# Gate-matrix phase: one-hot building, gate matmuls and interleaved expert-activation steps regrouped into a software pipeline

A Trainium2 kernel in Tile, reviewed for correctness before it was run.

## The reference

~~~python
import jax, jax.numpy as jnp
from jax import lax
import numpy as np
D_MODEL = 1024
BATCH = 1
SEQ = 512
DEPTH = 1
CHUNK = 64
EPS = 1e-6
LRU_WIDTH = D_MODEL
LRU_HEADS = 8
LRU_HEAD_DIM = LRU_WIDTH // LRU_HEADS
LRU_CONV = 4
LRU_C = 8.0
CONV_WIDTH = D_MODEL
CONV_GROUPS = 8
CONV_K = 3
N_BRANCHES = 2
IN_COLS = 2 * LRU_WIDTH + 3 * CONV_WIDTH + N_BRANCHES * D_MODEL
PEER_HEADS = 8
PEER_NKEYS = 128
PEER_N = PEER_NKEYS * PEER_NKEYS
PEER_DKEY = 256
PEER_HALF = PEER_DKEY // 2
PEER_TOPK = 16
PEER_BLOCK = 128
kernel_name = "hybrid_rglru_shortconv_peer"
def rmsnorm(x, g):
    xf = x.astype(jnp.float32)
    y = xf * lax.rsqrt(jnp.mean(xf * xf, axis=-1, keepdims=True) + EPS)
    return (y * g.astype(jnp.float32)).astype(x.dtype)
def causal_dwconv(x, w):
    k, c = w.shape
    return lax.conv_general_dilated(
        x, w[:, None, :].astype(x.dtype), window_strides=(1,), padding=[(k - 1, 0)],
        dimension_numbers=("NWC", "WIO", "NWC"), feature_group_count=c)
def rg_lru(x, w_a, b_a, w_x, b_x, lam):
    b, s, _ = x.shape
    xh = x.reshape(b, s, LRU_HEADS, LRU_HEAD_DIM)
    r = jax.nn.sigmoid(jnp.einsum("bshi,hij->bshj", xh, w_a).reshape(b, s, LRU_WIDTH) + b_a)
    i = jax.nn.sigmoid(jnp.einsum("bshi,hij->bshj", xh, w_x).reshape(b, s, LRU_WIDTH) + b_x)
    log_a = (-LRU_C * r.astype(jnp.float32)) * jax.nn.softplus(-lam.astype(jnp.float32))
    a = jnp.exp(log_a)
    mult = jnp.sqrt(-jnp.expm1(2.0 * log_a))
    u = mult * (i * x).astype(jnp.float32)
    def combine(left, right):
        a1, b1 = left
        a2, b2 = right
        return a1 * a2, a2 * b1 + b2
    _, h = lax.associative_scan(combine, (a, u), axis=1)
    return h.astype(x.dtype)
def token_mixers(xn, w_in, conv_a_w, conv_a_b, w_a, b_a, w_x, b_x, lam, conv_b_w, w_out):
    p = xn @ w_in
    splits = [LRU_WIDTH, 2 * LRU_WIDTH, 2 * LRU_WIDTH + CONV_WIDTH,
              2 * LRU_WIDTH + 2 * CONV_WIDTH, 2 * LRU_WIDTH + 3 * CONV_WIDTH,
              2 * LRU_WIDTH + 3 * CONV_WIDTH + D_MODEL]
    xa, ga, vb, bb, cb, ma, mb = jnp.split(p, splits, axis=-1)
    ya = rg_lru(causal_dwconv(xa, conv_a_w) + conv_a_b, w_a, b_a, w_x, b_x, lam) * jax.nn.gelu(ga)
    yb = bb * causal_dwconv(cb * vb, conv_b_w)
    merged = jax.nn.sigmoid(ma) * ya + jax.nn.sigmoid(mb) * yb
    return merged @ w_out
def peer(xn, w_q, sub_keys, u_tab, v_tab):
    b, s, d = xn.shape
    t = xn.reshape(-1, d)
    n_tok = t.shape[0]
    q = (t @ w_q).reshape(n_tok, PEER_HEADS, 2, PEER_HALF)
    sc = jnp.einsum("thpk,hpnk->thpn", q, sub_keys).astype(jnp.float32)
    s_top, i_top = lax.top_k(sc, PEER_TOPK)
    cand = s_top[:, :, 0, :, None] + s_top[:, :, 1, None, :]
    cand_idx = i_top[:, :, 0, :, None] * PEER_NKEYS + i_top[:, :, 1, None, :]
    kk = PEER_TOPK * PEER_TOPK
    best, pos = lax.top_k(cand.reshape(n_tok, PEER_HEADS, kk), PEER_TOPK)
    idx = jnp.take_along_axis(cand_idx.reshape(n_tok, PEER_HEADS, kk), pos, axis=-1)
    g = jax.nn.softmax(best, axis=-1).astype(xn.dtype)
    nb = n_tok // PEER_BLOCK
    def block(args):
        tb, ib, gb = args
        ue = u_tab[ib]
        act = jax.nn.gelu(jnp.einsum("phkd,pd->phk", ue, tb))
        ve = v_tab[ib]
        return jnp.einsum("phk,phkd->pd", gb * act, ve)
    out = lax.map(block, (t.reshape(nb, PEER_BLOCK, d),
                          idx.reshape(nb, PEER_BLOCK, PEER_HEADS, PEER_TOPK),
                          g.reshape(nb, PEER_BLOCK, PEER_HEADS, PEER_TOPK)))
    return out.reshape(b, s, d)
def setup_inputs(seed: int = 0) -> dict:
    key = jax.random.key(seed)
    ks = jax.random.split(key, 20)
    f = jnp.float32
    L = DEPTH
    def nrm(k, shape, scale):
        return jax.random.normal(k, shape, f) * scale
    x = nrm(ks[0], (BATCH, SEQ, D_MODEL), 1.0)
    norm1_g = 1.0 + nrm(ks[1], (L, D_MODEL), 0.02)
    w_in = nrm(ks[2], (L, D_MODEL, IN_COLS), D_MODEL ** -0.5)
    conv_a_w = nrm(ks[3], (L, LRU_CONV, LRU_WIDTH), LRU_CONV ** -0.5)
    conv_a_b = nrm(ks[4], (L, LRU_WIDTH), 0.01)
    w_a = nrm(ks[5], (L, LRU_HEADS, LRU_HEAD_DIM, LRU_HEAD_DIM), LRU_HEAD_DIM ** -0.5)
    b_a = nrm(ks[6], (L, LRU_WIDTH), 0.01)
    w_x = nrm(ks[7], (L, LRU_HEADS, LRU_HEAD_DIM, LRU_HEAD_DIM), LRU_HEAD_DIM ** -0.5)
    b_x = nrm(ks[8], (L, LRU_WIDTH), 0.01)
    a_init = jax.random.uniform(ks[9], (L, LRU_WIDTH), f, 0.9, 0.999)
    sig = a_init ** (1.0 / LRU_C)
    lru_lambda = jnp.log(sig) - jnp.log1p(-sig)
    conv_b_w = nrm(ks[10], (L, CONV_K, CONV_WIDTH), CONV_K ** -0.5)
    w_out = nrm(ks[11], (L, D_MODEL, D_MODEL), D_MODEL ** -0.5)
    norm2_g = 1.0 + nrm(ks[12], (L, D_MODEL), 0.02)
    peer_wq = nrm(ks[13], (L, D_MODEL, PEER_HEADS * PEER_DKEY), D_MODEL ** -0.5)
    peer_subkeys = nrm(ks[14], (L, PEER_HEADS, 2, PEER_NKEYS, PEER_HALF), PEER_HALF ** -0.5)
    peer_u = nrm(ks[15], (L, PEER_N, D_MODEL), D_MODEL ** -0.5)
    peer_v = nrm(ks[16], (L, PEER_N, D_MODEL), PEER_HEADS ** -0.5)
    final_g = 1.0 + nrm(ks[17], (D_MODEL,), 0.02)
    return {"x": x, "norm1_g": norm1_g, "w_in": w_in, "conv_a_w": conv_a_w, "conv_a_b": conv_a_b,
            "w_a": w_a, "b_a": b_a, "w_x": w_x, "b_x": b_x, "lru_lambda": lru_lambda,
            "conv_b_w": conv_b_w, "w_out": w_out, "norm2_g": norm2_g, "peer_wq": peer_wq,
            "peer_subkeys": peer_subkeys, "peer_u": peer_u, "peer_v": peer_v, "final_g": final_g}
def reference(x, norm1_g, w_in, conv_a_w, conv_a_b, w_a, b_a, w_x, b_x, lru_lambda,
              conv_b_w, w_out, norm2_g, peer_wq, peer_subkeys, peer_u, peer_v, final_g):
    h = x
    for l in range(DEPTH):
        xn = rmsnorm(h, norm1_g[l])
        h = h + token_mixers(xn, w_in[l], conv_a_w[l], conv_a_b[l], w_a[l], b_a[l], w_x[l], b_x[l],
                             lru_lambda[l], conv_b_w[l], w_out[l])
        h = h + peer(rmsnorm(h, norm2_g[l]), peer_wq[l], peer_subkeys[l], peer_u[l], peer_v[l])
    return rmsnorm(h, final_g)
_drawn_inputs = setup_inputs
def setup_inputs(seed=0):
    import zlib
    import numpy as np
    out = dict(_drawn_inputs(seed))
    spreads = {}
    factors = {'b_a': 51.297, 'b_x': 38.198, 'final_g': 8.238}
    for name, (base, spread) in spreads.items():
        noise = np.random.default_rng([zlib.crc32(name.encode()), seed]).standard_normal(out[name].shape)
        drawn = base * np.exp(spread * noise) if base else spread * noise
        out[name] = __import__('jax').numpy.asarray(drawn.astype(out[name].dtype))
    for name, factor in factors.items():
        out[name] = (out[name] * factor).astype(out[name].dtype)
    return out
~~~

## The kernel before

This version passed the check below.

~~~python
from contextlib import ExitStack, contextmanager
import concourse.bass as bass
import concourse.tile as tile
from concourse import mybir
from concourse.masks import make_identity
from concourse._compat import with_exitstack
F32 = mybir.dt.float32
F32R = mybir.dt.float32r
F16 = mybir.dt.float16
I32 = mybir.dt.int32
U32 = mybir.dt.uint32
AF = mybir.ActivationFunctionType
ALU = mybir.AluOpType
AX = mybir.AxisListType
P = 128
S = 512
D = 1024
KD = D // P
NTT = S // P
HEADS = 8
TOPK = 16
NKEY = 128
NDT = NTT - 1
TD = NDT * P
TG = TD - P
EPS = 1e-6
LRU_C = 8.0
GSC = 16384.0
NEG = -3.0e38
CROWS = [16 // (a + 1) for a in range(16)]
NC = sum(CROWS)
CGROUPS = [(0, 1, 16), (1, 1, 8), (2, 1, 5), (3, 1, 4), (4, 1, 3), (5, 3, 2), (8, 8, 1)]
OC = 8
AHEAD = 6
SPILL = 54
OB = 2
HST = (0,) * 3 + (1,) * 14 + (2,) * 3
HB = (6, 6, 0)
HX = (14, 15, 16)
HPRE = 2
WARM = 28
HPRO = 1
HPRO2 = 2
GSTEP = (1, 0, 0)
SB = 3
RB = 6
DR = 3
GTAIL = 0.5
LATE = 3
FP = (1, 2)
GLEFT = 3
GR = 3
TWO = ("xa", "xc", "cv", "hh", "yb", "gga", "sma")
@with_exitstack
def tile_block(ctx: ExitStack, tc: tile.TileContext, x, w_in, vecs, w_ax, w_out, n2row, w_q, skT,
               uT, u_tab, v_tab, frow, out):
    nc = tc.nc
    sync, act, dve, pool, pe = nc.sync, nc.scalar, nc.vector, nc.gpsimd, nc.tensor
    const = ctx.enter_context(tc.tile_pool(name="const", bufs=1))
    strm = ctx.enter_context(tc.tile_pool(name="strm", bufs=1))
    ps = ctx.enter_context(tc.tile_pool(name="ps", bufs=1, space=bass.MemoryType.PSUM))
    dram = ctx.enter_context(tc.tile_pool(name="dram", bufs=1, space=bass.MemoryType.DRAM))
    def ps_a(name):
        return ps.tile([P, 512], F32, tag="a", name=name, bufs=2)
    def ps_b(name):
        return ps.tile([P, 512], F32, tag="b", name=name, bufs=6)
    ident = const.tile([P, P], F32, name="ident")
    make_identity(nc, ident)
    vec = const.tile([P, 13, KD], F32, name="vec")
    one = const.tile([P, 1], F32, name="one")
    dve.memset(one, 1.0)
    act.activation(one, one, AF.Sqrt)
    x2d = dram.tile([NTT, P, D], F32, name="x2d")
    @contextmanager
    def pinned():
        bb = nc.cur_bb.bb
        n0 = len(bb.instructions)
        yield
        last = {}
        for ins in bb.instructions[n0:]:
            e = ins.engine
            if e in last and e != mybir.EngineType.SP:
                tc.add_manual_dep(ins, last[e].name, mybir.DependencyInfo(
                    mybir.DependencyClass.NoSync, mybir.DependencyReason.DATA), reason="order")
            last[e] = ins
    def load(src, name, nsub=None):
        raw = strm.tile([P, D], F32, tag="raw", name=f"raw_{name}", bufs=RB)
        dst = raw if nsub is None else raw.rearrange("p (a b) -> p a b", a=nsub)
        sync.dma_start(dst, src)
        return raw
    def split(raw, name, lo_eng, pl=None):
        hi = (pl or strm).tile([P, D], F32R, tag="hi", name=f"hi_{name}", bufs=SB)
        lo = (pl or strm).tile([P, D], F32R, tag="lo", name=f"lo_{name}", bufs=SB)
        act.activation(hi, raw, AF.Copy)
        lo_eng.tensor_tensor(lo, raw, hi, op=ALU.subtract)
        return hi, lo
    def load_split(src, name, lo_eng, nsub=None):
        return split(load(src, name, nsub), name, lo_eng)
    def sumsq(src, dst, pl, name):
        junk = pl.tile([P, D], F32, tag="junk", name=f"nj_{name}", bufs=1)
        act.activation(junk[:, :src.shape[1]], src, AF.Square, accum_out=dst)
    def rstd_of(ss, pl, name):
        n = ss.shape[1]
        ms, y, w = [pl.tile([P, n], F32, tag=f"nst{n}{m}", name=f"nst{m}_{name}", bufs=2) for m in range(3)]
        dve.tensor_scalar(ms, ss, 1.0 / D, EPS, op0=ALU.mult, op1=ALU.add)
        act.activation(y, ms, AF.Sqrt)
        dve.reciprocal(y, y)
        dve.scalar_tensor_tensor(w, y, ms, y, op0=ALU.mult, op1=ALU.mult)
        dve.tensor_scalar(w, w, -0.5, 1.5, op0=ALU.mult, op1=ALU.add)
        dve.tensor_tensor(y, y, w, op=ALU.mult)
        return y
    def turn(t, src, r, pts, pl, name):
        dg = pl.tile([P, P], F32, tag="dg", name=f"dg_{name}", bufs=NTT)
        dve.tensor_scalar(dg, ident, r, None, op0=ALU.mult)
        for k in range(KD):
            pe.matmul(pts[k][:, t * P:(t + 1) * P], src[:, k * P:(k + 1) * P], dg, start=True, stop=True)
    def turn_out(pts, g_row, hi, lo):
        for k in range(KD):
            g = vec[:, g_row, k:k + 1]
            act.activation(hi[:, k, :], pts[k], AF.Copy, scale=g)
            dve.scalar_tensor_tensor(lo[:, k, :], pts[k], g, hi[:, k, :], op0=ALU.mult, op1=ALU.subtract)
    def turn_ps(name):
        return [(ps_a if k < 2 else ps_b)(f"pt_{name}_{k}") for k in range(KD)]
    def mm3(pt, wh, wl, xh, xl, ks, start=True, stop=True):
        n = len(ks)
        for m, k in enumerate(ks):
            pe.matmul(pt, wh(k), xh(k), start=start and m == 0, stop=False)
            pe.matmul(pt, wh(k), xl(k), start=False, stop=False)
            pe.matmul(pt, wl(k), xh(k), start=False, stop=stop and m == n - 1)
    a1h = const.tile([P, KD, S], F32R, name="a1h")
    a1l = const.tile([P, KD, S], F32R, name="a1l")
    with ExitStack() as fctx:
        fp = fctx.enter_context(tc.tile_pool(name="fp", bufs=1))
        xs = []
        for t in range(NTT):
            xt = fp.tile([P, D], F32, name=f"x{t}")
            sync.dma_start(xt, x[t * P:(t + 1) * P, :])
            xs.append(xt)
        sync.dma_start(vec, vecs)
        sp = fp.tile([P, KD], F32, name="sp")
        def section(s, c):
            hi, lo = ins.pop((s, c)) if (s, c) in ins else load_split(w_in[s * KD + c], f"in{s}_{c}", dve)
            pt = ps_a(f"pin{s}_{c}") if s % 2 else ps_b(f"pin{s}_{c}")
            mm3(pt, lambda k: hi[:, k * P:(k + 1) * P], lambda k: lo[:, k * P:(k + 1) * P],
                lambda k: a1h[:, k, :], lambda k: a1l[:, k, :], range(KD))
            return pt
        def tmp(name, shape=None, dt=F32):
            tag = name.split("_")[0]
            return fp.tile(shape or [P, S], dt, tag=tag, name=name, bufs=2 if tag in TWO else 1)
        def wax_split(c):
            wax = tmp(f"wax_{c}", [P, 2, P])
            sync.dma_start(wax, w_ax[c])
            waxh = tmp(f"waxh_{c}", [P, 2, P], F32R)
            waxl = tmp(f"waxl_{c}", [P, 2, P], F32R)
            act.activation(waxh, wax, AF.Copy)
            dve.tensor_tensor(waxl, wax, waxh, op=ALU.subtract)
            return waxh, waxl
        ins = {}
        ss1 = fp.tile([P, NTT], F32, name="ss1")
        pts = turn_ps("n1")
        with pinned():
            for n in range(WARM):
                pe.transpose(pts[n % 2][:, :P], ident, ident)
            for t in range(NTT):
                sumsq(xs[t], ss1[:, t:t + 1], fp, f"n1_{t}")
                turn(t, xs[t], rstd_of(ss1[:, t:t + 1], fp, f"n1_{t}"), pts, fp, f"n1_{t}")
            raws = [load(w_in[s_ * KD], f"in{s_}_0") for s_ in (0, 1, 4)]
            ins[0, 0] = split(raws[0], "in0_0", dve)
            ins[1, 0] = split(raws[1], "in1_0", pool)
            turn_out(pts, 11, a1h, a1l)
            pin0 = section(0, 0)
            wax0 = wax_split(0)
            ins[4, 0] = split(raws[2], "in4_0", dve)
            lam = vec[:, 7, :]
            ab = fp.tile([P, KD], F32, name="sp_ab")
            y = fp.tile([P, KD], F32, name="sp_y")
            z = fp.tile([P, KD], F32, name="sp_z")
            z2 = fp.tile([P, KD], F32, name="sp_z2")
            q = fp.tile([P, KD], F32, name="sp_q")
            act.activation(ab, lam, AF.Abs)
            act.activation(y, ab, AF.Exp, scale=-1.0)
            dve.tensor_scalar(z, y, 2.0, None, op0=ALU.add)
            dve.reciprocal(z, z)
            dve.tensor_tensor(z, z, y, op=ALU.mult)
            dve.tensor_tensor(z2, z, z, op=ALU.mult)
            dve.tensor_scalar(q, z2, 1.0 / 19, 1.0 / 17, op0=ALU.mult, op1=ALU.add)
            for m in (15, 13, 11, 9, 7, 5, 3, 1):
                dve.tensor_tensor(q, q, z2, op=ALU.mult)
                dve.tensor_scalar(q, q, 1.0 / m, None, op0=ALU.add)
            dve.tensor_tensor(q, q, z, op=ALU.mult)
            dve.tensor_scalar(ab, lam, -1.0, 0.0, op0=ALU.mult, op1=ALU.max)
            dve.scalar_tensor_tensor(sp, q, 2.0, ab, op0=ALU.mult, op1=ALU.add)
            dve.tensor_scalar(sp, sp, LRU_C / 2.0, None, op0=ALU.mult)
        ml = fp.tile([P, KD, S], F32R, name="ml")
        mh = fp.tile([P, KD, S], F32R, tag="mh", name="mh", bufs=1)
        def v(row, c):
            return vec[:, row, c:c + 1]
        for c in range(KD):
            pxa = section(0, c) if c else pin0
            xa = tmp(f"xa_{c}", [P, S + 3])
            dve.memset(xa[:, 0:3], 0.0)
            act.activation(xa[:, 3:], pxa, AF.Copy)
            xc = tmp(f"xc_{c}")
            dve.tensor_scalar(xc, xa[:, 0:S], v(0, c), v(4, c), op0=ALU.mult, op1=ALU.add)
            for j in range(1, 4):
                dve.scalar_tensor_tensor(xc, xa[:, j:j + S], v(j, c), xc, op0=ALU.mult, op1=ALU.add)
            xch = tmp(f"xch_{c}", dt=F32R)
            xcl = tmp(f"xcl_{c}", dt=F32R)
            act.activation(xch, xc, AF.Copy)
            dve.tensor_tensor(xcl, xc, xch, op=ALU.subtract)
            waxh, waxl = wax_split(c) if c else wax0
            pga = section(1, c)
            gga = tmp(f"gga_{c}")
            act.activation(gga, pga, AF.Gelu_apprx_tanh)
            pcb = section(4, c)
            cbs = tmp(f"cbs_{c}")
            act.activation(cbs, pcb, AF.Copy)
            pgt = []
            for g in range(2):
                pt = ps_b(f"pgt{g}_{c}")
                mm3(pt, lambda k: waxh[:, g, :], lambda k: waxl[:, g, :],
                    lambda k: xch, lambda k: xcl, [0])
                pgt.append(pt)
            rg = tmp(f"rg_{c}")
            ig = tmp(f"ig_{c}")
            act.activation(rg, pgt[0], AF.Sigmoid, bias=v(5, c))
            act.activation(ig, pgt[1], AF.Sigmoid, bias=v(6, c))
            th = tmp(f"th_{c}")
            act.activation(th, rg, AF.Tanh, scale=sp[:, c:c + 1])
            sq = tmp(f"sq_{c}")
            act.activation(sq, th, AF.Sqrt)
            rc = tmp(f"rc_{c}")
            dve.tensor_scalar(rc, th, 1.0, None, op0=ALU.add)
            dve.reciprocal(rc, rc)
            aa = tmp(f"aa_{c}")
            dve.tensor_scalar(aa, th, -1.0, 1.0, op0=ALU.mult, op1=ALU.add)
            dve.tensor_tensor(aa, aa, rc, op=ALU.mult)
            dve.scalar_tensor_tensor(sq, sq, 2.0, rc, op0=ALU.mult, op1=ALU.mult)
            dve.tensor_tensor(ig, ig, xc, op=ALU.mult)
            dve.tensor_tensor(sq, sq, ig, op=ALU.mult)
            hh = tmp(f"hh_{c}")
            dve.tensor_tensor_scan(hh, aa, sq, initial=0.0, op0=ALU.mult, op1=ALU.add)
            dve.tensor_tensor(hh, hh, gga, op=ALU.mult)
            pvb = section(2, c)
            cv = tmp(f"cv_{c}", [P, S + 2])
            dve.memset(cv[:, 0:2], 0.0)
            dve.tensor_tensor(cv[:, 2:], pvb, cbs, op=ALU.mult)
            yb = tmp(f"yb_{c}")
            dve.tensor_scalar(yb, cv[:, 0:S], v(8, c), None, op0=ALU.mult)
            for j in range(1, 3):
                dve.scalar_tensor_tensor(yb, cv[:, j:j + S], v(8 + j, c), yb, op0=ALU.mult, op1=ALU.add)
            pbb = section(3, c)
            dve.tensor_tensor(yb, pbb, yb, op=ALU.mult)
            pma = section(5, c)
            sma = tmp(f"sma_{c}")
            act.activation(sma, pma, AF.Sigmoid)
            pmb = section(6, c)
            smb = tmp(f"smb_{c}")
            act.activation(smb, pmb, AF.Sigmoid)
            dve.tensor_tensor(hh, hh, sma, op=ALU.mult)
            dve.tensor_tensor(yb, yb, smb, op=ALU.mult)
            dve.tensor_tensor(hh, hh, yb, op=ALU.add)
            act.activation(mh[:, c, :], hh, AF.Copy)
            dve.tensor_tensor(ml[:, c, :], hh, mh[:, c, :], op=ALU.subtract)
        ss2 = fp.tile([P, 2, NTT], F32, name="ss2")
        t0 = const.tile([P, D], F32, name="t0")
        n2b = fp.tile([P, D], F32, name="n2b")
        sync.dma_start(n2b, n2row.partition_broadcast(P))
        def out_mm(pt, w, kp, t):
            hi, lo = w
            mm3(pt, lambda k: mh[:, k, t * P:(t + 1) * P], lambda k: ml[:, k, t * P:(t + 1) * P],
                lambda k: hi[:, (k % 2) * 512:(k % 2 + 1) * 512], lambda k: lo[:, (k % 2) * 512:(k % 2 + 1) * 512],
                [2 * kp, 2 * kp + 1], start=kp == 0, stop=kp == 3)
        def out_add(pt, h, t):
            sl = slice(h * 512, (h + 1) * 512)
            dve.tensor_tensor(xs[t][:, sl], pt, xs[t][:, sl], op=ALU.add)
            sumsq(xs[t][:, sl], ss2[:, h, t:t + 1], fp, f"n2_{h}_{t}")
        for h in range(2):
            pts = [ps_b(f"po{h}_{t}") for t in range(NTT)]
            held = []
            for kp in range(4):
                src = w_out[kp * 256:(kp + 1) * 256, h * 512:(h + 1) * 512].rearrange("(a p) d -> p a d", p=P)
                w = load_split(src, f"out{h}_{kp}", dve, nsub=2)
                if h == 1 and kp >= 2:
                    held.append((kp, w))
                    continue
                for t in range(NTT):
                    out_mm(pts[t], w, kp, t)
            for t in range(NTT):
                for kp, w in held:
                    out_mm(pts[t], w, kp, t)
                out_add(pts[t], h, t)
            if h == 0:
                act.activation(one, ss2[:, 0, 0:1], AF.Sqrt)
        pts = turn_ps("n2")
        for t in range(NTT):
            dve.tensor_tensor(ss2[:, 0, t:t + 1], ss2[:, 0, t:t + 1], ss2[:, 1, t:t + 1], op=ALU.add)
            r = rstd_of(ss2[:, 0, t:t + 1], fp, f"n2_{t}")
            turn(t, xs[t], r, pts, fp, f"n2_{t}")
            if t == 0:
                dve.scalar_tensor_tensor(t0, xs[0], r, n2b, op0=ALU.mult, op1=ALU.mult)
        turn_out(pts, 12, a1h, a1l)
        for t in range(NTT):
            act.dma_start(x2d[t], xs[t])
    gp = ctx.enter_context(tc.tile_pool(name="gp", bufs=1))
    eall = gp.tile([P, NTT, P], F32, name="eall")
    gall = gp.tile([P, NTT, P], F32, name="gall")
    ei0 = gp.tile([P, P], I32, name="ei0")
    w0 = gp.tile([P, P], F32, name="w0")
    d0 = gp.tile([P, P], F32, name="d0")
    ha = ctx.enter_context(tc.tile_pool(name="ha", bufs=1))
    gidx = {}
    rpool = [(gp, GR)]
    gcnt = [0]
    def gather(tab, n, name):
        ix = gidx.get(name, ei0[:, n:n + 1])
        rp, nb = rpool[gcnt[0] % len(rpool)]
        gcnt[0] += 1
        rows = rp.tile([P, D], F32, tag="rows", name=name, bufs=nb)
        ins = pool.indirect_dma_start(out=rows, out_offset=None, in_=tab,
                                in_offset=bass.IndirectOffsetOnAxis(ap=ix, axis=0))
        tc.keep_in_program_order(ins)
        return rows
    dq = []
    def gather_u(n):
        rows = gather(u_tab, n, f"ru{n}")
        dq.append(lambda: dve.scalar_tensor_tensor(rows, rows, 1.0, t0, op0=ALU.mult, op1=ALU.mult,
                                                   accum_out=d0[:, n:n + 1]))
    def drain(left):
        while len(dq) > left:
            dq.pop(0)()
    def gather_w(h):
        hs = slice(h * TOPK, (h + 1) * TOPK)
        act.activation(w0[:, hs], d0[:, hs], AF.Gelu_apprx_tanh)
        dve.tensor_tensor(w0[:, hs], w0[:, hs], gall[:, 0, hs], op=ALU.mult)
    def gather_v(n):
        rows = gather(v_tab, n, f"rv{n}")
        dq.append(lambda: dve.scalar_tensor_tensor(acc0, rows, w0[:, n:n + 1], acc0, op0=ALU.mult, op1=ALU.add))
    hg = {}
    hn = 0
    def h_tile(i, lo_eng):
        hi, lo = load_split(uT[i], f"u{i}", lo_eng)
        h_act(i, h_mm(i, hi, lo))
    def h_mm(i, hi, lo):
        pt = ps_a(f"ph{i}")
        mm3(pt[:, :TD], lambda k: hi[:, k * P:(k + 1) * P], lambda k: lo[:, k * P:(k + 1) * P],
            lambda k: a1h[:, k, P:], lambda k: a1l[:, k, P:], range(KD))
        return pt
    def h_act(i, pt):
        g = ha.tile([P, TD], F32, tag="hg", name=f"hg{i}", bufs=AHEAD)
        act.activation(g, pt[:, :TD], AF.Gelu_apprx_tanh)
        if i >= NKEY - SPILL:
            act.dma_start(hd[i - (NKEY - SPILL)], g)
        else:
            hg[i] = g
    def h_get(i):
        if i not in hg:
            hg[i] = ha.tile([P, TD], F32, tag="hg", name=f"hr{i}", bufs=AHEAD)
            sync.dma_start(hg[i], hd[i - (NKEY - SPILL)])
        return hg[i]
    hd = dram.tile([max(SPILL, 1), P, TD], F32, name="hd")
    hord = list(range(NKEY - SPILL, NKEY)) + list(range(NKEY - SPILL))
    nlag = SPILL + AHEAD
    gd = dram.tile([P, P, TG], F32, name="gd")
    pend = []
    def flush():
        while pend:
            h_act(*pend.pop(0))
    def h_load():
        nonlocal hn
        if hn < nlag:
            raws.append((hord[hn], load(uT[hord[hn]], f"u{hord[hn]}")))
            hn += 1
    def h_split(pl=None, lo_eng=pool, most=3):
        here = sum(1 for e in nxt if e[2] is None)
        if here < most - (pl is not None):
            pl = None
        elif pl is None or len(nxt) - here >= 3:
            return
        if raws:
            i, raw = raws.pop(0)
            nxt.append((i, split(raw, f"u{i}", lo_eng, pl), pl))
    def h_run():
        if nxt:
            i, (hi, lo), _ = nxt.pop(0)
            pend.append((i, h_mm(i, hi, lo)))
    raws, nxt = [], []
    def h_turn(n):
        for _ in range(n):
            if len(raws) < 2:
                h_load()
            h_run()
            h_split()
            flush()
    order = pinned()
    order.__enter__()
    with ExitStack() as qctx:
        qp = qctx.enter_context(tc.tile_pool(name="qp", bufs=1))
        ic = qp.tile([P, NC], F16, name="ic")
        pool.iota(ic, pattern=[[1, NC]], base=0, channel_multiplier=0, allow_small_or_imprecise_dtypes=True)
        def top16(items, w, nm):
            mrs = []
            for vals, idx, src in items:
                dve.max(vals[:, 0:8], src)
            for vals, idx, src in items:
                dve.max_index(idx[:, 0:8], vals[:, 0:8], src)
            for n, (vals, idx, src) in enumerate(items):
                mr = qp.tile([P, P], F32, tag="mr", name=f"mr_{nm}_{n}", bufs=NTT)
                dve.match_replace(out=mr[:, :w], in_to_replace=vals[:, 0:8], in_values=src, imm_value=NEG)
                mrs.append(mr)
            for mr, (vals, idx, src) in zip(mrs, items):
                dve.max(vals[:, 8:16], mr[:, :w])
            for mr, (vals, idx, src) in zip(mrs, items):
                dve.max_index(idx[:, 8:16], vals[:, 8:16], mr[:, :w])
        def cand(dst, a, b, eng):
            c0 = 0
            for (r0, nr, w) in CGROUPS:
                o = dst[:, :, c0:c0 + nr * w].rearrange("p t (r w) -> p t r w", r=nr)
                i0 = a[:, :, r0:r0 + nr].unsqueeze(3).to_broadcast([P, NTT, nr, w])
                i1 = b[:, :, 0:w].unsqueeze(2).to_broadcast([P, NTT, nr, w])
                eng.tensor_tensor(o, i0, i1, op=ALU.add)
                c0 += nr * w
        sks = qp.tile([P, 2 * HEADS, NKEY], F32, name="sks")
        NM = 2 * HEADS
        qraw, qsp, pqs, qsb, pcs = {}, {}, {}, {}, {}
        hv = {}
        def q_load(m):
            if m < NM:
                qraw[m] = load(w_q[m], f"q{m}")
        def q_split(m):
            if m < NM:
                qsp[m] = split(qraw[m], f"q{m}", dve if m == 0 else pool, qp if m > 1 else None)
        def q_mm(m):
            hi, lo = qsp.pop(m)
            pqs[m] = ps_a(f"pq{m}")
            mm3(pqs[m], lambda k: hi[:, k * P:(k + 1) * P], lambda k: lo[:, k * P:(k + 1) * P],
                lambda k: a1h[:, k, :], lambda k: a1l[:, k, :], range(KD))
        def q_out(m):
            qs = qp.tile([P, S], F32, tag="qs", name=f"qs{m}", bufs=2)
            act.activation(qs, pqs.pop(m), AF.Copy)
            qsb[m] = qs
        def sc_mm(m):
            qs = qsb.pop(m)
            pcs[m] = ps_b(f"pc{m}")
            for t in range(NTT):
                pe.matmul(pcs[m][:, t * P:(t + 1) * P], qs[:, t * P:(t + 1) * P], sks[:, m, :], start=True, stop=True)
        def sc_top(m):
            h, p2 = divmod(m, 2)
            if p2 == 0:
                hv[h] = dict(
                    st=qp.tile([P, 2, NTT, TOPK], F32, tag="st", name=f"st{h}", bufs=2),
                    si=qp.tile([P, 2, NTT, TOPK], U32, tag="si", name=f"si{h}", bufs=2))
            pc = pcs.pop(m)
            top16([(hv[h]["st"][:, p2, t, :], hv[h]["si"][:, p2, t, :], pc[:, t * P:(t + 1) * P])
                   for t in range(NTT)], P, f"s{m}")
        def head_cand(h):
            v_ = hv[h]
            st, si = v_["st"], v_["si"]
            sf = qp.tile([P, 2, NTT, TOPK], F32, tag="sf", name=f"sf{h}", bufs=2)
            dve.tensor_copy(sf, si)
            dve.tensor_scalar(sf[:, 0], sf[:, 0], float(NKEY), None, op0=ALU.mult)
            cv = qp.tile([P, NTT, NC], F32, tag="cv", name=f"cv{h}", bufs=2)
            ce = v_["ce"] = qp.tile([P, NTT, NC], F32, tag="ce", name=f"ce{h}", bufs=3)
            cand(cv, st[:, 0], st[:, 1], dve)
            cand(ce, sf[:, 0], sf[:, 1], pool)
            be = v_["be"] = qp.tile([P, NTT, TOPK], F32, tag="be", name=f"be{h}", bufs=3)
            po = qp.tile([P, NTT, TOPK], U32, tag="po", name=f"po{h}", bufs=2)
            pf = v_["pf"] = qp.tile([P, NTT, TOPK, 2], F16, tag="pf", name=f"pf{h}", bufs=2)
            top16([(be[:, t, :], po[:, t, :], cv[:, t, :]) for t in range(NTT)], NC, f"c{h}")
            dve.tensor_copy(pf, po.unsqueeze(3).to_broadcast([P, NTT, TOPK, 2]))
        def head_eq(h):
            v_ = hv[h]
            nm = qp.tile([P, NTT], F32, tag="nm", name=f"nm{h}", bufs=2)
            act.activation(nm, v_["be"][:, :, 0], AF.Copy, scale=-1.0)
            for t in range(NTT):
                act.activation(gall[:, t, h * TOPK:(h + 1) * TOPK], v_["be"][:, t, :], AF.Identity, bias=nm[:, t:t + 1])
            v_["ev"] = []
            for u in range(NTT // 2):
                eq = qp.tile([P, 2 * TOPK, NC], F16, tag="eq", name=f"eq{h}_{u}", bufs=2)
                ev = qp.tile([P, 2 * TOPK, NC], F32, tag="ev", name=f"ev{h}_{u}", bufs=4)
                dve.tensor_tensor(
                    eq.rearrange("p k (q b) -> p k q b", b=2),
                    ic.rearrange("p (q b) -> p q b", b=2).unsqueeze(1).to_broadcast([P, 2 * TOPK, NC // 2, 2]),
                    v_["pf"][:, 2 * u:2 * u + 2].rearrange("p t k b -> p (t k) b").unsqueeze(2)
                    .to_broadcast([P, 2 * TOPK, NC // 2, 2]), op=ALU.is_equal)
                v_["ev"].append((eq, ev))
        def head_mul(h, u, eng=None):
            eq, ev = hv[h]["ev"][u]
            (eng or pool).tensor_tensor(
                ev.rearrange("p (t k) c -> p t k c", t=2), eq.rearrange("p (t k) c -> p t k c", t=2),
                hv[h]["ce"][:, 2 * u:2 * u + 2, :].unsqueeze(2).to_broadcast([P, 2, TOPK, NC]), op=ALU.mult)
        def gates():
            gv = gall.rearrange("p t (h k) -> p (t h) k", h=HEADS)
            sm = qp.tile([P, NTT * HEADS], F32, name="sm")
            act.activation(gall, gall, AF.Exp)
            dve.tensor_reduce(sm, gv, op=ALU.add, axis=AX.X)
            dve.reciprocal(sm, sm)
            dve.tensor_tensor(gv, gv, sm.unsqueeze(2).to_broadcast([P, NTT * HEADS, TOPK]), op=ALU.mult)
        def head_sum(h):
            v_ = hv.pop(h)
            hs = slice(h * TOPK, (h + 1) * TOPK)
            for u in range(NTT // 2):
                dve.tensor_reduce(eall[:, 2 * u:2 * u + 2, hs], v_["ev"][u][1].rearrange("p (t k) c -> p t k c", t=2),
                                  op=ALU.add, axis=AX.X)
            dve.tensor_copy(ei0[:, hs], eall[:, 0, hs])
        q_load(0)
        q_load(1)
        q_split(0)
        q_split(1)
        sync.dma_start(sks, skT)
        q_load(2)
        for s_ in range(NM + 4):
            q_load(s_ + 3)
            q_split(s_ + 2)
            if s_ == 1:
                for _ in range(HPRE):
                    h_load()
                    h_split()
            if s_ < NM:
                q_mm(s_)
            if 0 <= s_ - 1 < NM:
                sc_mm(s_ - 1)
            if 0 <= s_ - 2 < NM:
                sc_top(s_ - 2)
            h, odd = divmod(s_ - 3, 2)
            if odd == 0:
                if 0 <= h < HEADS:
                    head_cand(h)
                if 0 <= h - 1 < HEADS - 1:
                    head_mul(h - 1, 1)
                if h == HEADS:
                    gates()
                    head_sum(h - 1)
            else:
                if h == HEADS - 1:
                    head_sum(h - 1)
                    head_eq(h)
                    head_mul(h, 0)
                    head_mul(h, 1, dve)
                else:
                    if 0 <= h < HEADS:
                        head_eq(h)
                        head_mul(h, 0)
                    if 0 <= h - 1 < HEADS - 1:
                        head_sum(h - 1)
            if s_ < NM:
                q_out(s_)
            if s_ in HX:
                while len(raws) < 2:
                    h_load()
                h_split(qp)
            h_turn(HST[s_])
    gsched = []
    for h in range(HEADS):
        for n in range(h * TOPK, (h + 1) * TOPK):
            gsched.append((gather_u, n))
        if h > 0:
            gsched.append((gather_w, h - 1))
            for n in range((h - 1) * TOPK, h * TOPK):
                gsched.append((gather_v, n))
    gsched.append((gather_w, HEADS - 1))
    for n in range((HEADS - 1) * TOPK, HEADS * TOPK):
        gsched.append((gather_v, n))
    gpos = [0]
    def gather_release(n, i):
        names, p = [], gpos[0]
        while len(names) < n and p < len(gsched):
            f, a = gsched[p]
            if f is not gather_w:
                names.append(("ru" if f is gather_u else "rv") + str(a))
            p += 1
        if names:
            t = dp.tile([P, 4], I32, tag="eix", name=f"eix{i}", bufs=4)
            for m, nm in enumerate(names):
                c = int(nm[2:])
                tc.keep_in_program_order(act.activation(t[:, m:m + 1], eall[:, 0, c:c + 1], AF.Copy))
                gidx[nm] = t[:, m:m + 1]
    def gather_steps(n, left=0):
        while n > 0 and gpos[0] < len(gsched):
            f, a = gsched[gpos[0]]
            f(a)
            drain(left)
            gpos[0] += 1
            if f is not gather_w:
                n -= 1
    sp = ctx.enter_context(tc.tile_pool(name="sp", bufs=1))
    with ExitStack() as gctx:
        op = gctx.enter_context(tc.tile_pool(name="op", bufs=1))
        io = op.tile([P, P, 2], F16, name="io")
        pool.iota(io, pattern=[[1, P], [0, 2]], base=0, channel_multiplier=0, allow_small_or_imprecise_dtypes=True)
        h_turn(HPRO)
        pte = ps_b("pte")
        ptg = ps_b("ptg")
        for t in range(NDT):
            pe.transpose(pte[:, t * P:(t + 1) * P], eall[:, 1 + t, :], ident)
            pe.transpose(ptg[:, t * P:(t + 1) * P], gall[:, 1 + t, :], ident)
        ei = op.tile([P, TD], I32, name="ei")
        e2 = op.tile([P, TD], I32, name="e2")
        ij = op.tile([P, TD // OC, 2, OC], F16, name="ij")
        gs = op.tile([P, TD], F32, name="gs")
        g12 = op.tile([P, TD // OC, 2, OC], F16, name="g12")
        def by_sub(tl):
            return tl.rearrange("p (s o) -> p s o", o=OC)
        dve.tensor_copy(ei, pte[:, :TD])
        dve.tensor_scalar(e2, ei, 7, None, op0=ALU.arith_shift_right)
        dve.tensor_copy(ij[:, :, 0, :], by_sub(e2))
        dve.tensor_scalar(e2, ei, NKEY - 1, None, op0=ALU.bitwise_and)
        dve.tensor_copy(ij[:, :, 1, :], by_sub(e2))
        dve.tensor_scalar(gs, ptg[:, :TD], GSC, None, op0=ALU.mult)
        dve.tensor_copy(g12[:, :, 0, :], by_sub(gs))
        dve.tensor_tensor(g12[:, :, 1, :], by_sub(gs), g12[:, :, 0, :], op=ALU.subtract)
        iob = io.unsqueeze(1).to_broadcast([P, OC, P, 2])
        h_turn(HPRO2)
        for t_ in range(NDT):
            stg = sp.tile([P, P, P], F32, tag="stg", name=f"stg{t_}", bufs=1)
            for s_ in range(P // OC):
                sub = t_ * (P // OC) + s_
                def bc(tl):
                    pairs = tl[:, sub].rearrange("p v (q b) -> p (v q) b", b=2)
                    return pairs.unsqueeze(2).to_broadcast([P, OC, P, 2])
                oij, o12 = [op.tile([P, OC, P, 2], F16, tag=n, name=f"{n}_{sub}", bufs=OB)
                            for n in ("oij", "o12")]
                dve.tensor_tensor(oij, iob, bc(ij), op=ALU.is_equal)
                oi = oij[:, :OC // 2].unsqueeze(1).to_broadcast([P, 2, OC // 2, P, 2])
                dve.tensor_tensor(o12.rearrange("p (v q) k b -> p v q k b", v=2), oi,
                                  bc(g12).rearrange("p (v q) k b -> p v q k b", v=2), op=ALU.mult)
                for q4 in range(OC // 4):
                    pg = ps_b(f"pg{sub}_{q4}")
                    for t in range(4):
                        o = pg[:, t * P:(t + 1) * P]
                        q, b = divmod(q4 * 4 + t, 2)
                        pe.matmul(o, oij[:, OC // 2 + q, :, b], o12[:, q, :, b], start=True, stop=False)
                        pe.matmul(o, oij[:, OC // 2 + q, :, b], o12[:, OC // 2 + q, :, b], start=False, stop=True)
                    tt = s_ * OC + q4 * 4
                    act.activation(stg[:, :, tt:tt + 4], pg.rearrange("p (t i) -> p i t", t=4), AF.Copy)
                if s_ % 2 == 0:
                    for _ in range(2 if s_ >= 8 else 1):
                        if len(raws) < RB:
                            h_load()
                    flush()
                    h_split(lo_eng=dve, most=2)
                if s_ % 2 == 1:
                    h_run()
                    gather_steps(GSTEP[(sub // 2) % len(GSTEP)], 2)
            if t_ < NDT - 1:
                for q4 in range(4):
                    sl = slice(q4 * 32, (q4 + 1) * 32)
                    sync.dma_start(gd[sl, :, t_ * P:(t_ + 1) * P].rearrange("i j t -> j i t"), stg[:, sl, :])
            for m in range(HB[t_]):
                if len(raws) < RB:
                    h_load()
                flush()
                h_split(lo_eng=dve, most=2)
                h_run()
        while nxt or raws:
            flush()
            h_split()
            h_run()
        drain(0)
        flush()
    order.__exit__(None, None, None)
    dp = ctx.enter_context(tc.tile_pool(name="dp", bufs=1))
    rpool.append((dp, DR))
    acc0 = dp.tile([P, D], F32, name="acc0")
    dve.memset(acc0, 0.0)
    accs = [[ps_b(f"acc{t}_{h}") for h in range(2)] for t in range(NDT)]
    gdone = sum(1 for f, _ in gsched[:gpos[0]] if f is not gather_w)
    ng = 2 * P - gdone
    wts = [2 if i < NKEY - nlag else GTAIL if i < NKEY - 4 else 0 for i in range(NKEY)]
    pace, done = [], 0
    for i in range(NKEY):
        want = -(-ng * sum(wts[:i + 1]) // sum(wts))
        pace.append(int(want) - done)
        done = int(want)
    x2s = []
    ssf = dp.tile([P, NTT, 2], F32, name="ssf")
    ssg = dp.tile([P, NTT], F32, name="ssg")
    def finish(t):
        x2 = x2s[t]
        for h in range(2):
            hsl = slice(h * 512, (h + 1) * 512)
            if t == 0:
                dve.tensor_tensor(x2[:, hsl], x2[:, hsl], acc0[:, hsl], op=ALU.add)
            else:
                dve.scalar_tensor_tensor(x2[:, hsl], accs[t - 1][h], 1.0 / GSC, x2[:, hsl],
                                         op0=ALU.mult, op1=ALU.add)
            act.activation(x2s[-1][:, hsl], x2[:, hsl], AF.Square, accum_out=ssf[:, t, h:h + 1])
        dve.tensor_tensor(ssg[:, t:t + 1], ssf[:, t, 0:1], ssf[:, t, 1:2], op=ALU.add)
        r = rstd_of(ssg[:, t:t + 1], dp, f"nf_{t}")
        for h in range(2):
            hsl = slice(h * 512, (h + 1) * 512)
            if t in FP:
                act.activation(x2[:, hsl], x2[:, hsl], AF.Copy, scale=r)
                pool.tensor_tensor(x2[:, hsl], x2[:, hsl], fgb[:, hsl], op=ALU.mult)
            else:
                dve.scalar_tensor_tensor(x2[:, hsl], x2[:, hsl], r, fgb[:, hsl], op0=ALU.mult, op1=ALU.mult)
            sync.dma_start(out[t * P:(t + 1) * P, hsl], x2[:, hsl])
    def v_mm(i, t, hi, lo, wh, wl, hs=(0, 1)):
        ts = slice(t * P, (t + 1) * P)
        first, last = i == 0, i == NKEY - 1
        for h in hs:
            hsl = slice(h * 512, (h + 1) * 512)
            pe.matmul(accs[t][h], wh[:, ts], hi[:, hsl], start=first, stop=False)
            pe.matmul(accs[t][h], wh[:, ts], lo[:, hsl], start=False, stop=False)
        for h in hs:
            hsl = slice(h * 512, (h + 1) * 512)
            pe.matmul(accs[t][h], wl[:, ts], hi[:, hsl], start=False, stop=last)
    late = []
    vr = {}
    fgb = None
    for i in range(NKEY):
        raw = vr.pop(i) if i in vr else load(v_tab[i * P:(i + 1) * P, :], f"v{i}")
        hi, lo = split(raw, f"v{i}", dve)
        gt = dp.tile([P, TG], F32, tag="gt", name=f"gt{i}", bufs=4)
        sync.dma_start(gt, gd[i])
        wf = dp.tile([P, TD], F32, tag="wf", name=f"wf{i}", bufs=2)
        wh = dp.tile([P, TD], F32R, tag="wh", name=f"wh{i}", bufs=3)
        wl = dp.tile([P, TD], F32R, tag="wl", name=f"wl{i}", bufs=3)
        hv_ = h_get(i)
        dve.tensor_tensor(wf[:, :TG], gt, hv_[:, :TG], op=ALU.mult)
        dve.tensor_tensor(wf[:, TG:], stg[:, i, :], hv_[:, TG:], op=ALU.mult)
        act.activation(wh, wf, AF.Copy)
        dve.tensor_tensor(wl, wf, wh, op=ALU.subtract)
        if i < NKEY - LATE:
            for t in range(NDT):
                v_mm(i, t, hi, lo, wh, wl)
        else:
            late.append((hi, lo, wh, wl))
        if hn < NKEY:
            h_tile(hord[hn], dve)
            hn += 1
        gather_release(pace[i], i)
        gather_steps(pace[i], GLEFT)
        if i == NKEY - LATE - 1:
            for j in range(i + 1, NKEY):
                vr[j] = load(v_tab[j * P:(j + 1) * P, :], f"v{j}")
            fgb = dp.tile([P, D], F32, tag="rows", name="fgb", bufs=DR)
            sync.dma_start(fgb, frow.partition_broadcast(P))
            x2s.extend(load(x2d[t], f"x2s{t}") for t in range(NTT))
            x2s.append(dp.tile([P, D], F32, tag="rows", name="junk", bufs=DR))
            drain(0)
            finish(0)
    for t in range(NDT):
        for h in range(2):
            for m, a in enumerate(late):
                v_mm(NKEY - LATE + m, t, *a, (h,))
        finish(t + 1)
def _layout(inp):
    import numpy as np
    a = {k: np.asarray(v) for k, v in inp.items()}
    c = np.ascontiguousarray
    vecs = np.concatenate([a["conv_a_w"][0], a["conv_a_b"], a["b_a"], a["b_x"], a["lru_lambda"],
                           a["conv_b_w"][0], a["norm1_g"], a["norm2_g"]], axis=0)
    return {
        "x": c(a["x"][0]),
        "w_in": c(a["w_in"][0].reshape(KD, P, 56, P).transpose(2, 1, 0, 3)).reshape(56, P, D),
        "vecs": c(vecs.reshape(13, KD, P).transpose(2, 0, 1)),
        "w_ax": c(np.stack([a["w_a"][0], a["w_x"][0]], axis=2)),
        "w_out": c(a["w_out"][0]),
        "n2row": c(a["norm2_g"]),
        "w_q": c(a["peer_wq"][0].reshape(KD, P, 16, P).transpose(2, 1, 0, 3)).reshape(16, P, D),
        "skT": c(a["peer_subkeys"][0].reshape(16, NKEY, P).transpose(2, 0, 1)),
        "uT": c(a["peer_u"][0].reshape(NKEY, P, KD, P).transpose(0, 3, 2, 1)).reshape(NKEY, P, D),
        "u_tab": c(a["peer_u"][0]),
        "v_tab": c(a["peer_v"][0]),
        "frow": c(a["final_g"].reshape(1, D)),
    }
_INS = ["x", "w_in", "vecs", "w_ax", "w_out", "n2row", "w_q", "skT", "uT", "u_tab", "v_tab", "frow"]
def kernel(**inputs):
    import concourse.bacc as _bacc
    import concourse.tile as _tile
    from concourse import mybir as _mybir
    from concourse.bass_utils import run_bass_kernel_spmd as _run
    nc = _bacc.Bacc("TRN2", target_bir_lowering=False, num_devices=1)
    lay = _layout(inputs)
    arrays, args = {}, []
    for name in _INS:
        arrays[f"in_{name}_dram"] = lay[name]
        args.append(nc.dram_tensor(f"in_{name}_dram", lay[name].shape, _mybir.dt.from_np(lay[name].dtype),
                                   kind="ExternalInput").ap())
    args.append(nc.dram_tensor("out_0_dram", (S, D), F32, kind="ExternalOutput").ap())
    with _tile.TileContext(nc) as tc:
        tile_block(tc, *args)
    r = _run(nc, [arrays], core_ids=[0])
    return r.results[0]["out_0_dram"].reshape(1, S, D)
~~~

## The change

The gate phase builds one-hot operands on the Vector engine, multiplies them on the Tensor engine and copies the result into `stg`, while expert-activation tiles are split and multiplied in between. The change issues the one-hot operands two sub-blocks ahead of the matmuls that use them. It also wraps one step of expert-tile work around each pair of sub-blocks: the high part of one tile is split first, the gate work runs in the middle, then come its low part, and the matmul and the Gelu of the oldest tile in `nxt`. This is meant to keep the in-order Vector, Scalar and Tensor queues from waiting on one another.

~~~diff
--- before.py
+++ after.py
@@ -609,50 +609,68 @@
         dve.tensor_scalar(gs, ptg[:, :TD], GSC, None, op0=ALU.mult)
         dve.tensor_copy(g12[:, :, 0, :], by_sub(gs))
         dve.tensor_tensor(g12[:, :, 1, :], by_sub(gs), g12[:, :, 0, :], op=ALU.subtract)
         iob = io.unsqueeze(1).to_broadcast([P, OC, P, 2])
+        def one_hot(sub):
+            def bc(tl):
+                pairs = tl[:, sub].rearrange("p v (q b) -> p (v q) b", b=2)
+                return pairs.unsqueeze(2).to_broadcast([P, OC, P, 2])
+            oij, o12 = [op.tile([P, OC, P, 2], F16, tag=n, name=f"{n}_{sub}", bufs=OB) for n in ("oij", "o12")]
+            dve.tensor_tensor(oij, iob, bc(ij), op=ALU.is_equal)
+            oi = oij[:, :OC // 2].unsqueeze(1).to_broadcast([P, 2, OC // 2, P, 2])
+            dve.tensor_tensor(o12.rearrange("p (v q) k b -> p v q k b", v=2), oi,
+                              bc(g12).rearrange("p (v q) k b -> p v q k b", v=2), op=ALU.mult)
+            return oij, o12
+        def gate_mm(sub, oij, o12):
+            for q4 in range(OC // 4):
+                pg = ps_b(f"pg{sub}_{q4}")
+                for t in range(4):
+                    o = pg[:, t * P:(t + 1) * P]
+                    q, b = divmod(q4 * 4 + t, 2)
+                    pe.matmul(o, oij[:, OC // 2 + q, :, b], o12[:, q, :, b], start=True, stop=False)
+                    pe.matmul(o, oij[:, OC // 2 + q, :, b], o12[:, OC // 2 + q, :, b], start=False, stop=True)
+                tt = sub * OC % P + q4 * 4
+                act.activation(stg[:, :, tt:tt + 4], pg.rearrange("p (t i) -> p i t", t=4), AF.Copy)
+        def h_step(mid):
+            if len(raws) < RB:
+                h_load()
+            made = None
+            if len(nxt) < SB and raws:
+                k_, raw = raws.pop(0)
+                hi = strm.tile([P, D], F32R, tag="hi", name=f"hi_u{k_}", bufs=SB)
+                act.activation(hi, raw, AF.Copy)
+                made = k_, raw, hi
+            mid()
+            if made:
+                k_, raw, hi = made
+                lo = strm.tile([P, D], F32R, tag="lo", name=f"lo_u{k_}", bufs=SB)
+                dve.tensor_tensor(lo, raw, hi, op=ALU.subtract)
+                nxt.append((k_, (hi, lo), None))
+            h_run()
+            flush()
+        NSUB = NDT * P // OC
+        ohs = {u: one_hot(u) for u in range(OB)}
         h_turn(HPRO2)
         for t_ in range(NDT):
             stg = sp.tile([P, P, P], F32, tag="stg", name=f"stg{t_}", bufs=1)
-            for s_ in range(P // OC):
-                sub = t_ * (P // OC) + s_
-                def bc(tl):
-                    pairs = tl[:, sub].rearrange("p v (q b) -> p (v q) b", b=2)
-                    return pairs.unsqueeze(2).to_broadcast([P, OC, P, 2])
-                oij, o12 = [op.tile([P, OC, P, 2], F16, tag=n, name=f"{n}_{sub}", bufs=OB)
-                            for n in ("oij", "o12")]
-                dve.tensor_tensor(oij, iob, bc(ij), op=ALU.is_equal)
-                oi = oij[:, :OC // 2].unsqueeze(1).to_broadcast([P, 2, OC // 2, P, 2])
-                dve.tensor_tensor(o12.rearrange("p (v q) k b -> p v q k b", v=2), oi,
-                                  bc(g12).rearrange("p (v q) k b -> p v q k b", v=2), op=ALU.mult)
-                for q4 in range(OC // 4):
-                    pg = ps_b(f"pg{sub}_{q4}")
-                    for t in range(4):
-                        o = pg[:, t * P:(t + 1) * P]
-                        q, b = divmod(q4 * 4 + t, 2)
-                        pe.matmul(o, oij[:, OC // 2 + q, :, b], o12[:, q, :, b], start=True, stop=False)
-                        pe.matmul(o, oij[:, OC // 2 + q, :, b], o12[:, OC // 2 + q, :, b], start=False, stop=True)
-                    tt = s_ * OC + q4 * 4
-                    act.activation(stg[:, :, tt:tt + 4], pg.rearrange("p (t i) -> p i t", t=4), AF.Copy)
-                if s_ % 2 == 0:
-                    for _ in range(2 if s_ >= 8 else 1):
-                        if len(raws) < RB:
-                            h_load()
-                    flush()
-                    h_split(lo_eng=dve, most=2)
-                if s_ % 2 == 1:
-                    h_run()
-                    gather_steps(GSTEP[(sub // 2) % len(GSTEP)], 2)
+            for s2 in range(P // OC // 2):
+                sub = t_ * (P // OC) + 2 * s2
+                def mid():
+                    for u in (sub, sub + 1):
+                        gate_mm(u, *ohs.pop(u))
+                    for u in (sub + OB, sub + OB + 1):
+                        if u < NSUB:
+                            ohs[u] = one_hot(u)
+                if s2 >= 4 and len(raws) < RB:
+                    h_load()
+                h_step(mid)
+                gather_steps(GSTEP[(sub // 2) % len(GSTEP)], 2)
             if t_ < NDT - 1:
                 for q4 in range(4):
                     sl = slice(q4 * 32, (q4 + 1) * 32)
                     sync.dma_start(gd[sl, :, t_ * P:(t_ + 1) * P].rearrange("i j t -> j i t"), stg[:, sl, :])
             for m in range(HB[t_]):
-                if len(raws) < RB:
-                    h_load()
-                flush()
-                h_split(lo_eng=dve, most=2)
-                h_run()
+                h_step(lambda: None)
         while nxt or raws:
             flush()
             h_split()
             h_run()
~~~

## The check

The check is the build for the chip, then a run in the instruction-level simulator with its race detector on. The run must end, and the outputs must be finite and agree with the reference within bounds. The ways it can end:

A. it passes
B. a data race: two accesses to the same memory (SBUF, PSUM or DRAM) that nothing orders, a PSUM bank conflict among them
C. a semaphore race: a wait that different increments can meet, or an increment or clear that is not ordered with a wait and can change what the wait sees
D. deadlock or hang: instructions wait on each other for ever, whether the build finds the cycle, the simulator stops, or the run times out
E. NaN or inf turns up in an output or on the way
F. wrong values: finite, but they differ from the reference by more than the check allows
G. a read of memory that was never written or still holds another tile's data, or an access out of bounds
H. the build refuses the kernel: no space, an operand or instruction that the hardware rules do not allow, or a check of the builder such as low-precision accumulation
I. the chip stops the program with an error

## The review, before the run

The whole region is inside `order = pinned()`, so every engine except SP runs in program order. The main risk is therefore a slot cycle: a tile first written before the last access to the tile whose slot it takes. Each tag is checked for that.

**`oij`/`o12`, `bufs=OB` = 2.** `ohs` starts with sub-blocks 0 and 1. Each `mid()` runs `gate_mm(u, *ohs.pop(u))` for `sub` and `sub + 1`, and only then `one_hot(sub + 2)` and `one_hot(sub + 3)`. Every reader of the old pair precedes the first write of the new pair. `NSUB` is 3*128/8 = 48, and `if u < NSUB` stops the lookahead at the end, so `ohs` finishes empty. The lookahead crosses a `t_` boundary safely because `one_hot` does not touch `stg`.

**`hi`/`lo`, `bufs=SB` = 3.** This place deserves the least trust: the limit rises from `most=2` to `len(nxt) < SB`, and `hi` and `lo` are now written on either side of `mid()`.
- Replaying the query phase gives 20 runs, three entries in `nxt` and one raw. All the `qp` entries have been consumed by then.
- `h_turn(HPRO)` and `h_turn(HPRO2)` add three runs and keep `nxt` at three, so the first `h_step` skips the split and only runs.
- Later steps begin with at most two unrun entries. The third slot's old tile was read by an `h_mm` emitted in an earlier step.
- The new `hi` on ACT thus waits on an earlier PE instruction, and `lo` follows the same rule. `h_run` pops the oldest entry, so its `lo` has already been emitted.

**`raw`, `bufs=RB` = 6.** Loads happen only while `len(raws) < RB`, and never inside `mid()`. The popped raw keeps its slot until `lo`, but at most five others are then waiting. The next load comes after that `lo`.

**Counts.** Entry is `hn` = 27 with 23 runs. The 24 pair steps plus `HB` = 6 + 6 give 36 more runs, making 59, and the closing `while nxt or raws` performs the 60th. Loads reach `nlag` = 60 at the second step of `t_ = 2`. Positions 54 to 59 leave `hg[0..5]` resident, so `h_get(i)` in the value loop finds its tile and never indexes `hd` negatively.

**PSUM.** `ph` uses tag `a` with two buffers, and `flush()` directly follows `h_run()`, so each bank's Gelu is emitted before the next matmul. `pg` uses tag `b` with six buffers; four are used per step, each followed by its ACT copy. The `start`/`stop` flags are unchanged: each 128-column group finishes before the next `start=True` in that bank. The PSUM page says such a start clears bits rather than data, so finished columns keep their sums.

**`stg`, `bufs=1`.** The next `stg` is first written after the four `gd` stores have been emitted. SP is not pinned, but a raw load whose slot release depends on the new `stg` writes cannot be scheduled ahead of the store that those writes need.

**Indices and scoping.** `tt = sub * OC % P + q4 * 4` parses as `(sub*8) % 128 + q4*4`, which equals the old `s_ * OC + q4 * 4`. `stg` is a closure variable rebound before each use. `mid` is called in the iteration that defines it, so its `sub` is current. The inner `sub` of `one_hot` and `gate_mm` is a parameter.

**Gathers.** `sub // 2` for even `sub` equals the old value for the odd one, so eight gathers are issued as before. `drain(2)` still leaves at most two rows pending before a new one takes the third `GR` slot.

**hg and DRAM.** Six `hg` slots with spill DMAs issued in order are unchanged. So are the `gd` and `hd` addressing and their tracked dependencies.

**Space, dtypes, numerics.** There are no new tags, shapes or buffer counts. The operations on each value are the same: an F32R `hi` by Copy, `lo` by subtraction, and the same fp16 one-hots. No read precedes its write.

Chances: A 93%, B 1%, C 0.5%, D 3%, E 0.5%, F 1%, G 0.5%, H 0.4%, I 0.1%.

Forecast: A.

## The result

The version passed the check. It also gave the right result on a Trainium2 chip.

## Which parts matter

Each of these was run through the same check:

- the change without its part at lines 616 to 644 (from `for s_ in range(P // OC):`) of the kernel before: passed the check
- the change without its part at lines 650 to 654 (from `if len(raws) < RB:`) of the kernel before: passed the check

## Why

The region is emitted between `order.__enter__()` and `order.__exit__(None, None, None)`. Every engine except SP therefore keeps program order. Under that rule the danger is a slot whose release sits behind work that itself needs the slot. The changed code avoids this at each reused tag.

**One-hot tiles, two slots.** `mid()` first emits `gate_mm(u, *ohs.pop(u))` for `sub` and `sub + 1`, then `one_hot(u)` for the next two. All Tensor reads of the old pair precede the Vector write that takes their slots. `if u < NSUB` stops at 48. Without it, `tl[:, sub]` would be sliced at index 48 of a dimension of 48 (not run).

**`hi` and `lo`, three slots.** The guard is now `len(nxt) < SB`, and the two tiles are written on either side of `mid()`. The changed loop is entered with three entries in `nxt`, so the first `h_step` splits nothing and only runs one. Every later step begins with at most two entries. The third slot's last reader is an `h_mm` from an earlier step. In these later steps that tile's Gelu, emitted by `flush()` right after `h_run()`, already precedes the new `hi` in the Scalar queue. For its slot, the new `hi` thus waits on nothing the Scalar queue has not already passed.

**`ph`, two PSUM slots.** `flush()` follows each `h_run()`, so no matmul waits on a Gelu that comes later. Suppose it ran only every fourth step. The third `h_mm` would come first in code, then the fourth step's `gate_mm`, then its `pg` copies, then the first Gelu. The third `h_mm` would wait for the first Gelu's slot. That Gelu would sit behind `pg` copies that wait for a `gate_mm` behind the same `h_mm`, which is a deadlock (not run).

**`raw`, six slots.** In the changed loops a load is emitted only under `len(raws) < RB` and never inside `mid()`. When a raw is popped at most five others remain, and its `lo` is emitted before the next load.

**Counts.** Replaying `HST`, `HPRE`, `HX`, `HPRO` and `HPRO2` gives 27 loads, 23 runs, three entries in `nxt` and one raw on entry to the changed loop. The 24 pair steps and twelve `HB` steps add 36 runs. The closing loop makes the 60th. Loads reach `nlag` = 60 in the second step of the last `t_`, so `hg[0]` to `hg[5]` exist when the value loop starts. The closing loop never loads, so this count matters. Had only 54 tiles been loaded, `h_get(0)` would have indexed `hd` at 0 - 74 (not run).

**Column index.** `tt = sub * OC % P + q4 * 4` groups as `(sub * OC) % P`. Without `% P`, sub-block 16 would write at column 128 of a 128-column `stg` (not run). `stg` is looked up when `gate_mm` is called, and the lookahead calls only `one_hot`, so no early write reaches the wrong `stg`.

**Numbers.** The same operations act on the same values, and the `start`/`stop` flags of the gate groups are unchanged.

Two partial runs passed. With the old sub-block loop put back, the two prefetched one-hot pairs are written and never read by a matmul, and `h_step` serves only the `HB` steps. With the old `HB` body put back, the pair loop stands alone. Each half therefore also works with the other's old form. Neither run isolates the guard, the order inside `mid()` or the place of `flush()`, so those explanations rest on the code. Whether the change made the kernel faster is not shown.

## On a chip

For this version the main question a simulator pass leaves open is closed: it also gave the right result on a Trainium2 chip. The Trainium skill's PSUM page says that two engines on one bank and quadrant at once raise an error and can return wrong data. The result reported shows correct values on the chip but gives no timing, so the hoped-for overlap rests on nothing shown.

## The review in hindsight

The forecast was right. The deciding step was the replay of the slot counts for `hi` and `lo`: "the first `h_step` skips the split and only runs", and then "Later steps begin with at most two unrun entries". That turned the raised limit from a suspicion into a count. The replay of `HST` and the `HB` steps, ending in 59 runs plus one from the closing loop, agrees with the code when it is done again.

One argument is thinner than it could be. The review says `hi` "waits on an earlier PE instruction". It does not add that the Gelu of that same matmul stands earlier in the Scalar queue, so the wait adds nothing new. For `stg`, the sentence about SP scheduling argues only that a load cannot overtake the store. It names no load that could have depended on the new `stg`.

## What to carry to other kernels

When work is moved ahead in a region where each engine keeps program order, list for every reused tag the last reader of the old tile and the first writer of the new one, and check that the reader is emitted first. When a limit on live entries is raised to the full slot count, replay the queue from its real state on entry, because the first trip can differ from the rest. Count loads and runs to the end of the phase as well, since a later loop may depend on which tiles are already resident.
